# A change to a kernel

A Trainium2 kernel in Tile. Each change is traced through the code before it is run; then its result is given, and at the end why.

## The inputs

From the reference program:

~~~python
D_MODEL = 1024
BATCH = 1
SEQ = 512
DEPTH = 1
BRANCH_WIDTH = D_MODEL
N_BRANCH = 3
EPS = 1e-6
NEG_INF = -1e30
FORCED = 1e4
LRU_WIDTH = BRANCH_WIDTH
LRU_BLOCKS = 8
LRU_BLOCK = LRU_WIDTH // LRU_BLOCKS
CONV_WIDTH = 4
LRU_C = 8.0
NSA_HEADS = 16
NSA_KV_HEADS = 4
NSA_GROUP = NSA_HEADS // NSA_KV_HEADS
NSA_HEAD_DIM = BRANCH_WIDTH // NSA_HEADS
NSA_WIDTH = NSA_HEADS * NSA_HEAD_DIM
CMP_BLOCK = 32
CMP_STRIDE = 16
CMP_HIDDEN = 256
SLC_BLOCK = 64
SLC_TOP_N = 8
SLC_Q_BLOCK = 64
WINDOW = 256
Q_BLOCK = 128
GLA_HEADS = 4
GLA_KEY_WIDTH = D_MODEL // 2
GLA_VALUE_WIDTH = BRANCH_WIDTH
GLA_DK = GLA_KEY_WIDTH // GLA_HEADS
GLA_DV = GLA_VALUE_WIDTH // GLA_HEADS
GLA_GATE_RANK = 16
GLA_TAU = 16.0
GLA_CHUNK = 32
REL_BUCKETS = 32
REL_MAX_EXACT = 16
REL_MAX_DIST = 128
D_FF = -(-8 * D_MODEL // (3 * 256)) * 256
IN_WIDTH = sum(IN_SIZES)
DEPTH_2 = 2
N_MIXERS = 2
SSD_D_INNER = 2 * D_MODEL
SSD_HEAD_DIM = 64
SSD_N_HEADS = SSD_D_INNER // SSD_HEAD_DIM
SSD_N_GROUPS = 4
def setup_inputs(seed=0):
    out = dict(first_inputs(seed))
    for name, value in second_inputs(seed + 1).items():
        if name != "x":
            out[name + "_2"] = value
    return out
def setup_inputs(seed=0):
    import zlib
    import numpy as np
    out = dict(_drawn_inputs(seed))
    spreads = {}
    factors = {'lru_b_gates': 8.0,
     'ssd_conv_b_2': 8.0,
     'ssd_d_2': 8.0,
     'ssd_norm_w_2': 8.0,
     'moe_b_router_group_2': 8.0,
     'moe_b_router_expert_2': 7.078}
    for name, (base, spread) in spreads.items():
        noise = np.random.default_rng([zlib.crc32(name.encode()), seed]).standard_normal(out[name].shape)
        drawn = base * np.exp(spread * noise) if base else spread * noise
        out[name] = jnp.asarray(drawn.astype(out[name].dtype))
    for name, factor in factors.items():
        out[name] = (out[name] * factor).astype(out[name].dtype)
    return out
~~~

## The kernel

This version passes the check below. Parts that the changes do not touch are left out, as marked.

~~~python
import math
from contextlib import ExitStack
import numpy as np
import concourse.bass as bass
import concourse.tile as tile
from concourse import mybir
F = mybir.dt.float32
R = mybir.dt.float32r
BF = mybir.dt.bfloat16
I32 = mybir.dt.int32
U32 = mybir.dt.uint32
AF = mybir.ActivationFunctionType
# ... lines 13 to 17 left out
D = 1024
# ... lines 19 to 38 left out
    for _ in range(n):
# ... lines 40 to 43 left out
        self.t, self.at = t, 0
    def tile(self, shape, dtype, **kw):
        n = int(np.prod(shape[1:]))
        v = self.t[:shape[0], self.at:self.at + n]
        self.at += n
        return v if len(shape) == 2 else v.rearrange("p (a b) -> p a b", b=shape[-1])
class Cols:
    def __init__(self):
        self.parts, self.at, self.n = [], {}, 0
# ... lines 53 to 56 left out
        self.at[name] = (self.n, a.shape[1])
# ... lines 58 to 101 left out
class Slot:
    def __init__(self, base, i):
        pair = lambda name, n, at: [base.in_slot(f"{k}{name}_{i}", i, [128, n], d, 4 * at) for k, d in (("raw", F), ("lo", R))]
# ... lines 105 to 112 left out
class Base:
    SLOTS = 7
    def __init__(self, ctx, tc, a, out):
# ... lines 116 to 118 left out
        self.ps = self.pool(ctx, "ps", space=PSUM)
# ... lines 120 to 124 left out
        self.ident = self.cc("ident")
# ... lines 126 to 131 left out
        nc.alloc_sbuf_tensor("slots", [128, (self.SLOTS + 4) * 2048], F)
        self.slots = [Slot(self, i) for i in range(self.SLOTS)]
        self.order, self.at = range(5), 0
# ... lines 135 to 143 left out
    def pool(self, st, name, bufs=1, **kw):
# ... lines 145 to 149 left out
    def mm(self, name="mm", tag=None):
        tag = tag or next(iter(self.ptags))
        return self.pm.tile([128, 512], F, name=name, tag=tag, bufs=self.ptags[tag])
    def acc(self, name="acc"):
        return self.ps.tile([128, 512], F, name=name, tag="acc", bufs=2)
    def tp(self, name="tp"):
        return self.ps.tile([128, 512], F, name=name, tag="tp", bufs=2)
# ... lines 157 to 160 left out
    def split(self, raw, hi, lo):
        nc = self.nc
        nc.scalar.activation(hi, raw, AF.Copy)
        nc.vector.tensor_tensor(lo, raw, hi, op=OP.subtract)
    def in_slot(self, name, i, shape, dtype, at=0):
        return self.nc.alloc_sbuf_tensor_at(name, shape, dtype, offset=self.slot0 + 8192 * i + at).ap()
    def stage_in(self, name):
        return [self.in_slot(f"{name}{i}", self.SLOTS + 2 * i, [128, 8, 512], R) for i in range(2)]
# ... lines 169 to 171 left out
    def piece(self, segs, r0, kn):
        nc = self.nc
        hi = self.wsp.tile([128, 4, 512], R, name="whi")
        rows = []
        for j, half in enumerate(self.wslot().half):
# ... lines 177 to 186 left out
            nc.scalar.activation(h, t[:, :, :o], AF.Copy)
# ... lines 188 to 190 left out
    def g_fm(self, segs, x, evac, K=8):
        nc = self.nc
        width = sum(n for _, _, n in segs)
        nt = -(-width // 128)
        ps = [None] * nt
        for kc in range(0, K, 4):
            kn = min(4, K - kc)
            hi, lo = self.piece(segs, kc * 128, kn)
            for j in range(nt):
                m = min(128, width - 128 * j)
                if kc == 0:
                    ps[j] = self.mm()
# ... lines 203 to 210 left out
    def g_tm(self, segs, x, evac, K=8, wrow=0, spread=False):
        nc = self.nc
        width = sum(n for _, _, n in segs)
        ps, ws = [None] * 4, {}
# ... lines 215 to 218 left out
        for kc, t in order:
            kn = min(4, K - kc)
            if kc not in ws:
                ws[kc] = self.piece(segs, wrow + kc * 128, kn)
            hi, lo = ws[kc]
            if kc == 0:
                ps[t] = self.mm()
# ... lines 226 to 233 left out
    def g_out(self, w, x, evac, wrow=0):
        nc = self.nc
        ws = [self.piece([(w, 512 * h, 512)], wrow, 4) for h in range(2)]
        for t in range(4):
            for h in range(2):
                ps = self.mm()
# ... lines 240 to 257 left out
    def split2(self, halves):
        nc = self.nc
        hi = self.wsp.tile([128, 8, 256], R, name="whi")
        rows = []
        for j, (t, lo) in enumerate(halves):
# ... lines 263 to 265 left out
            else:
                nc.scalar.activation(h, t, AF.Copy)
# ... lines 268 to 273 left out
    def g_fm2(self, segs, x, evac):
        nc = self.nc
        width = sum(n for _, _, n in segs)
        hi, lo = self.piece2(segs, 0)
        for j in range(-(-width // 128)):
            m = min(128, width - 128 * j)
            ps = self.mm("lin", "lin")
# ... lines 281 to 289 left out
    def g_tm2(self, segs, x, evac):
        nc = self.nc
        width = sum(n for _, _, n in segs)
        hi, lo = self.piece2(segs, 0)
        for t in range(4):
            ps = self.mm("lin", "lin")
# ... lines 296 to 304 left out
    def lin_fm(self, *a, **kw):
        for _ in self.g_fm(*a, **kw):
            pass
    def lin_tm(self, *a, **kw):
        for _ in self.g_tm(*a, **kw):
            pass
    def rsqrt(self, pool, ss, scale, eps, name, r=None):
# ... lines 312 to 314 left out
        r = pool.tile([128, n], F, name=name) if r is None else r
# ... lines 316 to 333 left out
    def load_cols(self, pool, rows, t, name):
# ... lines 335 to 340 left out
        ps = self.tp()
        nc.tensor.transpose(ps[:, :n], t[:n, :], self.ident[:n, :n])
# ... lines 343 to 345 left out
    def transpose_split(self, src, hi, lo, t, res=False):
        nc = self.nc
        c = slice(128 * t, 128 * t + 128)
        for h in range(2):
            ps = self.tp()
            for k in range(4):
                nc.tensor.transpose(ps[:, 128 * k:128 * k + 128], src[:, 512 * h + 128 * k:512 * h + 128 * k + 128], self.ident)
            v = ps.rearrange("p (k t) -> p k t", k=4)
            H, L = hi[:, 4 * h:4 * h + 4, c], lo[:, 4 * h:4 * h + 4, c]
            if res:
                v = v.rearrange("p k (j r) -> p k r j", r=4)
                H, L = (w.rearrange("p k (r j) -> p k r j", r=4) for w in (H, L))
            nc.scalar.activation(H, v, AF.Copy)
            nc.vector.tensor_tensor(L, v, H, op=OP.subtract)
class Block1:
# ... lines 361 to 372 left out
    def block1_in(self, st, hT):
        nc, a = self.nc, self.a
        with ExitStack() as s2:
            p = self.pool(s2, "in0", bufs=2)
            x = p.tile([128, 4, D], F, name="x0", bufs=1)
            g = p.tile([128, D], F, name="g0", bufs=1)
# ... lines 379 to 383 left out
            for t in range(4):
                j = p.tile([128, D], F, name="j0")
                ss = p.tile([128, 1], F, name="ss0", bufs=4)
                nc.scalar.activation(j, x[:, t], AF.Square, accum_out=ss)
                r = self.rsqrt(p, ss, 1.0 / D, 1e-6, "r0")
# ... lines 389 to 405 left out
    def lru(self, hT, yd, side):
# ... lines 407 to 412 left out
        def conv(n, j, T, ps):
# ... lines 414 to 416 left out
            nc.scalar.activation(xp[:, 3:], ps, AF.Copy)
# ... lines 418 to 422 left out
            def gates():
                th = []
                for g in range(2):
                    pg = self.mm("pg", "lg")
# ... lines 427 to 443 left out
        def gate(j, T, ps):
            v = T[3][:, j]
            nc.scalar.activation(v, ps, AF.Copy)
# ... lines 447 to 466 left out
        def run(units):
            for n, _ in enumerate(units):
# ... lines 469 to 478 left out
        for n in range(4):
            T = [p.tile([128, 2, 512], F, name=v, bufs=2) for v in ("t4", "a4", "u4", "g4")]
# ... lines 481 to 483 left out
            run(self.g_fm2([(w_in, 1024 + 256 * n, 256)], x, lambda j, ps: gate(j, T, ps)))
# ... lines 485 to 491 left out
    def nsa_tables(self, st, q):
        nc, a = self.nc, self.a
        p = self.np0 = self.pool(st, "nsa0", side="right")
        self.kcH = p.tile([128, 4, 32], R, name="kcH")
        self.kcL = p.tile([128, 4, 32], R, name="kcL")
        self.vc = p.tile([128, 4, 4, 128], R, name="vc")
# ... lines 498 to 508 left out
        ps = self.tp()
# ... lines 510 to 523 left out
        ps = self.tp()
# ... lines 525 to 537 left out
    def cmp_setup(self, st):
# ... lines 539 to 542 left out
        for ty in range(2):
            pp = self.tp()
            self.nc.tensor.transpose(pp[:64, :32], pos[:, ty], self.ident[:32, :32])
# ... lines 546 to 550 left out
    def cmp_keys(self, x):
        nc = self.nc
        for ty in range(2):
            def ev(j, ps):
                t = self.ckt[ty]
                for h in range(2):
                    s = ps[64 * h:64 * h + 64]
                    v = s.rearrange("p (c j e) -> p e j c", e=2, j=8)
                    nc.scalar.activation(t[0:64, 2 * j + h], v[:, 0], AF.Copy)
                    nc.vector.tensor_copy(t[64:128, 2 * j + h], v[:, 1])
            yield from self.g_fm2([(self.a["w_in"][0], 3072 + 256 * ty, 256)], x, ev)
    def cmp_hidden(self, ty):
        nc, a, q = self.nc, self.a, self.cq
        hid = q.tile([128, 2, 4, 31], F, name=f"hid{ty}")
        w1 = [self.wslot().whole[0].rearrange("p (k f) -> p k f", k=8) for _ in range(2)]
        for jh in range(2):
            nc.sync.dma_start(w1[jh], a["cmp_w1"][0, ty, 1024 * jh:1024 * jh + 1024].rearrange("(j p) f -> p j f", p=128))
        for m in range(2):
            ph = self.mm("ph", "lg")
# ... lines 570 to 587 left out
    def cmp_out(self, ty):
# ... lines 589 to 591 left out
        if ty == 0:
# ... lines 593 to 599 left out
            for e in range(2):
                r = slice(64 * e, 64 * e + 64)
                nc.scalar.activation(self.kcH[r], z, AF.Copy)
                nc.vector.tensor_tensor(self.kcL[r, e::2], z[:, e::2], self.kcH[0:64, e::2], op=OP.subtract)
        else:
# ... lines 605 to 611 left out
            zh = q.tile([32, 4, 64], R, name="zh")
            nc.scalar.activation(zh, z, AF.Copy)
            zl = q.tile([32, 4, 64], R, name="zl")
            nc.vector.tensor_tensor(zl, z, zh, op=OP.subtract)
            for h in range(4):
                r = slice(32 * h, 32 * h + 32)
                nc.scalar.activation(self.vc[r, :, h, 0:64], zh, AF.Copy)
                nc.vector.tensor_copy(self.vc[r, :, h, 64:128], zl)
    def nsa_q(self, g, x):
        Q = self.nQ[g] = self.ngp.tile([128, 4, 512], R, name="Q", bufs=2)
        nc = self.nc
        H, L = (slice(0, 64), slice(64, 128))[::1 - 2 * (g % 2)]
        def ev(j, ps):
            for h in range(2):
                s = ps[64 * h:64 * h + 64]
                hi = Q[H, 2 * j + h]
                nc.scalar.activation(hi, s, AF.Copy, scale=0.125)
                nc.vector.scalar_tensor_tensor(Q[L, 2 * j + h], s, 0.125, hi, op0=OP.mult, op1=OP.subtract)
        yield from self.g_fm2([(self.a["w_in"][0], 2048 + 256 * g, 256)], x, ev)
    def nsa_kv(self, hf, x):
        nc, w_in, p = self.nc, self.a["w_in"][0], self.ngp
        o = hf * 128
        for g in range(2):
            KL = self.nKL[(2 * hf + g) % 3]
            self.nK[2 * hf + g] = p.tile([128, 2, 512], R, name="KH", bufs=3), KL
            nc.gpsimd.memset(KL[64 - 64 * g:128 - 64 * g].bitcast(F), 0.0)
            self.nV[2 * hf + g] = p.tile([128, 4, 2, 128], R, name="V", bufs=3)
        def ev_k(j, ps):
            for g in range(2):
# ... lines 641 to 643 left out
                nc.scalar.activation(KH[r, j], s, AF.Copy)
                nc.vector.tensor_tensor(KL[r, j], s, KH[r, j], op=OP.subtract)
                nc.scalar.activation(KH[64 - 64 * g:128 - 64 * g, j], s, AF.Copy)
        def ev_v(t, ps):
            v = ps[:, 0:256].rearrange("p (y g d) -> p y g d", y=2, g=2)
            for g in range(2):
                V = self.nV[2 * hf + g]
                nc.scalar.activation(V[:, t, :, 0:64], v[:, :, g], AF.Copy)
# ... lines 652 to 654 left out
    def nsa_gates(self, x):
        nc, w_in = self.nc, self.a["w_in"][0]
        def ev(j, ps):
# ... lines 658 to 661 left out
            for t in range(4):
                nc.tensor.transpose(pt[:, 48 * t:48 * t + 48], gt[:, 128 * t:128 * t + 128], self.ident[:48, :48])
# ... lines 664 to 671 left out
    def nsa_cmp(self, g):
        nc, sp = self.nc, self.nsp
        Q = self.nQ[g]
        pc = self.mm("pc", "lg")
# ... lines 676 to 698 left out
    def nsa_a(self, g, b, ty, out):
# ... lines 700 to 709 left out
        L = sp.tile([128, 4], F, name="L", bufs=4)
        S = []
        per = 512 // n if n <= 256 else 1
        for h in range(4):
            at = h % per * n
            if at == 0:
                ps = self.mm("lg", "lg")
# ... lines 717 to 723 left out
            nc.vector.tensor_tensor_reduce(out=s, in0=ps[:, at:at + n], in1=self.ring[h][:, o:o + n], scale=1.0,
                                           scalar=-3.0e38, op0=OP.add, op1=OP.max, accum_out=M[:, h:h + 1])
            S.append(s)
            if h % 2:
                m = slice(h - 1, h + 1)
                nc.vector.tensor_scalar(M[:, m], M[:, m], -1.0, None, op0=OP.mult)
                for i in (h - 1, h):
                    nc.scalar.activation(S[i], S[i], AF.Exp, bias=M[:, i:i + 1], accum_out=L[:, i:i + 1])
# ... lines 732 to 738 left out
    def nsa_pv(self, O, src, V, first):
        nc, tp = self.nc, self.ntp
        pt = self.tp()
        for h in range(4):
            nc.tensor.transpose(pt[:, 128 * h:128 * h + 128], src(h), self.ident)
        ph = tp.tile([128, 512], R, name="ph")
        pl = tp.tile([128, 512], R, name="pl")
# ... lines 746 to 748 left out
    def nsa_pc(self, O, C, g):
        nc, tp = self.nc, self.ntp
        pt = self.tp()
        nc.tensor.transpose(pt[:, 0:128], C, self.ident)
        ph = tp.tile([128, 512], R, name="ph")[:, 0:128]
        pl = tp.tile([128, 512], R, name="pl")[:, 0:128]
# ... lines 755 to 759 left out
    def nsa_c(self, g, b, ty, A, C, yd):
# ... lines 761 to 763 left out
        if ty == 0:
            self.nO = self.acc("O")
            order = [(kb, kb) for kb in range(b + 1)]
        elif b == 0:
# ... lines 768 to 778 left out
        nc.scalar.activation(t, O[64:128], AF.Copy)
        y = self.ny
        nc.scalar.activation(y, O[0:64], AF.Copy)
# ... lines 782 to 785 left out
    def nsa(self, x, yd, fills):
# ... lines 787 to 793 left out
        for _ in self.nsa_a(*steps[0], nxt):
            pass
        for n, (g, b, ty) in enumerate(steps):
# ... lines 797 to 820 left out
            with hp():
                for _ in c:
                    pass
                for _ in after:
# ... lines 825 to 837 left out
    def gla_project(self, h, x, p):
# ... lines 839 to 843 left out
        def ev_qk(j, ps):
            nc.scalar.activation(qk[:, j], ps, AF.Copy, scale=(128.0 ** -0.5, 1.0)[j])
        def ev_v(t, ps):
            nc.scalar.activation(v[:, t], ps[:, :256], AF.Copy)
# ... lines 848 to 854 left out
    def gla_head(self, h, yd):
# ... lines 856 to 859 left out
        pg = self.mm("pg", "lg")
# ... lines 861 to 891 left out
        at = self.mm("at", "lg")
# ... lines 893 to 917 left out
        for c in range(3):
            nc.tensor.transpose(kt[:, 128 * c:128 * c + 128], kD[:, 128 * c:128 * c + 128], self.ident)
        kT = q.tile([128, 3, 128], F, name="kT")
        nc.scalar.activation(kT, kt[:, :384].rearrange("p (c d) -> p c d", c=3), AF.Copy)
        yield
        st = None
        for c in range(4):
# ... lines 925 to 934 left out
            po = self.acc("po")
# ... lines 936 to 940 left out
            nc.scalar.activation(j, po[:, :256], AF.Square, accum_out=ss[:, c:c + 1])
# ... lines 942 to 947 left out
        for e in range(2):
            pt = self.tp()
            for c in range(4):
                nc.tensor.transpose(pt[:, 128 * c:128 * c + 128], y[:, c, 128 * e:128 * e + 128], self.ident)
            t = q.tile([128, 512], F, name="yct")
            nc.scalar.activation(t, pt, AF.Copy)
            nc.sync.dma_start(yd[2 * h + e], t)
    def gla(self, x, yd, proj, extra):
        fill = Fill()
        for h in range(4):
# ... lines 958 to 962 left out
            for _ in self.gla_head(h, yd):
# ... lines 964 to 979 left out
    def merge_branch(self, b, yd, acc, p, th, mh):
        nc, a = self.nc, self.a
        yh = p.tile([128, 8, 512], R, name="yh")
        yl = p.tile([128, 8, 512], R, name="yl")
# ... lines 984 to 987 left out
        for c in range(2):
            def ev(j, ps):
                o = acc[:, 4 * c + j]
# ... lines 991 to 996 left out
                if b == 2:
                    hi, lo = mh[0][:, 4 * c + j], mh[1][:, 4 * c + j]
                    nc.scalar.activation(hi, o, AF.Copy, scale=0.5)
                    nc.vector.scalar_tensor_tensor(lo, o, 0.5, hi, op0=OP.mult, op1=OP.subtract)
            self.lin_fm([(a["w_branch"][0, b], 512 * c, 512)], lambda k: (yh[:, k], yl[:, k]), ev)
    def norm_add(self, p, o, ss, g, x, name, t):
# ... lines 1003 to 1005 left out
        r = self.rsqrt(p, s, 1.0 / D, 1e-6, name)
        nc.vector.scalar_tensor_tensor(o, o, r, g, op0=OP.mult, op1=OP.mult)
        nc.vector.tensor_tensor(x[:, t], x[:, t], o, op=OP.add)
    def block1_out(self, mh, x1, hT):
        nc, a = self.nc, self.a
        with ExitStack() as s2:
            p = self.pool(s2, "out1", bufs=2)
            o = p.tile([128, 4, D], F, name="o1", bufs=1)
            ss = p.tile([128, 8], F, name="o1ss", bufs=1)
            s2_ = p.tile([128, 4], F, name="h2ss", bufs=1)
            g1 = self.row(p, a["norm_g"][0, 1], D, "g1")
            g2 = self.row(p, a["norm_g"][0, 2], D, "g2")
# ... lines 1018 to 1020 left out
            for h in range(2):
                def ev(t, ps):
                    sl = slice(512 * h, 512 * h + 512)
                    nc.scalar.activation(o[:, t, sl], ps, AF.Copy)
                    j = p.tile([128, 512], F, name="j1")
                    nc.scalar.activation(j, ps, AF.Square, accum_out=ss[:, 2 * t + h:2 * t + h + 1])
                    if h == 1:
                        self.norm_add(p, o[:, t], ss, g1, x1, "n1", t)
                        jj = p.tile([128, D], F, name="jj")
                        nc.scalar.activation(jj, x1[:, t], AF.Square, accum_out=s2_[:, t:t + 1])
                        r = self.rsqrt(p, s2_[:, t:t + 1], 1.0 / D, 1e-6, "n2")
# ... lines 1032 to 1035 left out
    def ffn(self, hT, x1):
# ... lines 1037 to 1039 left out
        with ExitStack() as s2:
            p = self.pool(s2, "ffn", bufs=2)
            o = [v[:, t] for v in (self.in_slot(f"o2_{i}", 5 + i, [128, 2, D], F) for i in range(2)) for t in range(2)]
            ss = p.tile([128, 8], F, name="o2ss", bufs=1)
            g3 = self.row(p, a["norm_g"][0, 3], D, "g3")
            for part, (c0, c1) in enumerate(((0, 6), (6, 11))):
                H = {}
                for c in range(c0, c1):
                    sg = [None] * 2
                    def ev(j, ps):
# ... lines 1050 to 1053 left out
                        else:
                            t = sg[j - 2]
                            nc.vector.tensor_tensor(t, t, ps, op=OP.mult)
                            hi = p.tile([128, 512], R, name="hh", bufs=14)
                            lo = p.tile([128, 512], R, name="hl", bufs=14)
                            nc.scalar.activation(hi, t, AF.Copy, scale=0.5)
                            nc.vector.scalar_tensor_tensor(lo, t, 0.5, hi, op0=OP.mult, op1=OP.subtract)
                            H[2 * (c - c0) + j - 2] = (hi, lo)
                    self.lin_fm([(w1, 256 * c, 256), (w1, 2816 + 256 * c, 256)], x, ev)
                for h in range(2):
                    def ev(t, ps):
                        w = o[t][:, 512 * h:512 * h + 512]
                        if part == 0:
                            nc.scalar.activation(w, ps, AF.Copy)
# ... lines 1068 to 1070 left out
                        nc.scalar.activation(j, w, AF.Square, accum_out=ss[:, 2 * t + h:2 * t + h + 1])
                        if h == 1:
                            self.norm_add(p, o[t], ss, g3, x1, "n3", t)
                    self.lin_tm([(w2, 512 * h, 512)], lambda k: H[k], ev, K=2 * (c1 - c0), wrow=256 * c0,
                                spread=part == h == 1)
    def block1(self, st):
# ... lines 1077 to 1080 left out
        with ExitStack() as s1:
# ... lines 1082 to 1085 left out
            with ExitStack() as sb, ExitStack() as sr, ExitStack() as sc:
# ... lines 1087 to 1103 left out
                with ExitStack() as s2:
# ... lines 1105 to 1108 left out
                    with ExitStack() as s3:
# ... lines 1110 to 1112 left out
                        self.nKL = [self.in_slot(f"KL{i}", 4, [128, 2, 512], R, 4096 * i) for i in range(2)]
                        self.nKL.append(self.ngp.tile([128, 2, 512], R, name="KL"))
# ... lines 1115 to 1117 left out
                        for _ in self.cmp_hidden(0):
# ... lines 1119 to 1124 left out
                        for _ in self.cmp_hidden(1):
# ... lines 1126 to 1150 left out
                self.banks(s1, mm=4)
                with ExitStack() as s2:
                    mp = self.pool(s2, "mrg1")
                    mh = [mp.tile([128, 8, 512], R, name=f"mh{i}") for i in range(2)]
                    with ExitStack() as s3:
                        p = self.pool(s3, "mrg2", bufs=1)
                        acc = p.tile([128, 8, 512], F, name="macc")
                        for b in (1, 0, 2):
                            if b == 0:
                                th = [tp.tile([128, 512], F, name="mth", bufs=8) for _ in range(8)]
                                for j, t in enumerate(th):
                                    nc.sync.dma_start(t, td[j])
                            elif b == 2:
                                th = []
                                for _ in self.merge_gates(hT, b, tp, th, self.g_fm, 512):
                                    pass
                            self.merge_branch(b, yd[b], acc, p, th, mh)
                    sr.close()
                    self.xres = self.pool(st, "xres", side="right")
                    x1 = self.xres.tile([128, 4, D], F, name="x1")
# ... lines 1171 to 1174 left out
class Block2:
    ALPHA = 4.0 ** 0.25
    def ln_stats(self, p, x, t, sums, j, out=(None, None)):
        nc = self.nc
        nm = p.tile([128, 1], F, name="lnm", bufs=4) if out[0] is None else out[0]
        nc.vector.tensor_tensor(nm, sums[:, 0:1], sums[:, 1:2], op=OP.add)
        nc.vector.tensor_scalar(nm, nm, -1.0 / D, None, op0=OP.mult)
        ss = p.tile([128, 1], F, name="lnss", bufs=4)
        nc.scalar.activation(j, x[:, t], AF.Square, bias=nm, accum_out=ss)
        return nm, self.rsqrt(p, ss, 1.0 / D, 1e-5, "ln", out[1])
# ... lines 1185 to 1191 left out
    def ssd(self, x):
        nc, a, tc = self.nc, self.a, self.tc
        w = a["ssd_w_in_2"][0]
        with ExitStack() as st:
            self.banks(st, mm=4)
# ... lines 1197 to 1218 left out
            def ev_dt(j, ps):
                z = Scratch(q.tile([128, 2048], F, name="dtz", tag="xsT"))
                r = z.tile([32, 512], F)
                nc.scalar.activation(r, ps[:32], AF.Copy)
                pt = self.tp()
                for c in range(4):
                    nc.tensor.transpose(pt[:, 32 * c:32 * c + 32], r[:, 128 * c:128 * c + 128], self.ident[:32, :32])
# ... lines 1226 to 1248 left out
            def conv(n, ps, out):
                xp = q1.tile([128, 515], F, name="xp")
                nc.gpsimd.memset(xp[:, :3], 0.0)
                nc.scalar.activation(xp[:, 3:], ps, AF.Copy)
# ... lines 1253 to 1263 left out
            def project(g):
# ... lines 1265 to 1276 left out
                for c in range(4):
                    nc.tensor.transpose(pt[:, 128 * c:128 * c + 128], BT[:, 128 * c:128 * c + 128], self.ident)
                nc.scalar.activation(Bt, pt.rearrange("p (c n) -> p c n", c=4), AF.Copy)
            def prep(g, c):
# ... lines 1281 to 1291 left out
                for j in range(4):
                    nc.tensor.transpose(px[:, 128 * j:128 * j + 128], xsT[:, j, cl], self.ident)
                xs = q1.tile([128, 512], F, name="xs")
                nc.scalar.activation(xs, px, AF.Copy)
# ... lines 1296 to 1307 left out
            def main(g, c, pre, state, y):
# ... lines 1309 to 1322 left out
                if c:
                    yo = self.acc("yo")
# ... lines 1325 to 1327 left out
                yd = self.acc("yd")
# ... lines 1329 to 1333 left out
            yh, yl = (self.in_slot(n, 5 + i, [128, 4, 512], R) for i, n in enumerate(("ssd_yh", "ssd_yl")))
            def zgate(g, y):
                nwr = q.tile([128, 512], F, name="nwr", bufs=1)
                self.bc_row(nwr, a["ssd_norm_w_2"][0, 512 * g:512 * g + 512])
                def ev_z(t, ps):
# ... lines 1339 to 1343 left out
                    nc.scalar.activation(z, y[:, t], AF.Square, accum_out=ss)
# ... lines 1345 to 1347 left out
            def finish(g, y):
                for t in range(4):
                    c = slice(128 * t, 128 * t + 128)
                    pt = self.tp()
                    for j in range(4):
                        nc.tensor.transpose(pt[:, 128 * j:128 * j + 128], y[:, t, 128 * j:128 * j + 128], self.ident)
                    v = pt.rearrange("p (j t) -> p j t", j=4)
                    nc.scalar.activation(yh[:, :, c], v, AF.Copy)
                    nc.vector.tensor_tensor(yl[:, :, c], v, yh[:, :, c], op=OP.subtract)
            def out_proj(g):
                def ev_o(t, h, ps):
# ... lines 1359 to 1362 left out
                    nc.vector.scalar_tensor_tensor(xv, xv, 1.0, ps, op0=OP.mult, op1=OP.add, accum_out=sums[:, t, h:h + 1])
                yield from self.g_out(a["ssd_w_out_2"][0], lambda k: (yh[:, k], yl[:, k]), ev_o, wrow=512 * g)
            fill = Fill()
            for _ in project(0):
# ... lines 1367 to 1394 left out
            lny = q.tile([128, 2, D], F, name="lny", tag="ssy", bufs=1)
            self.route_with(out_proj(3), x, 0, sums, q, lambda n: xt[:, n % 4].rearrange("p (k t) -> p k t", k=4),
                            lambda t: q.tile([128, D], BF, name="lnj", tag="zt", bufs=1),
                            lny)
class Attn:
# ... lines 1400 to 1402 left out
        ps = a["positions_2"]
# ... lines 1404 to 1434 left out
    def att_tile(self, x, t, stats):
# ... lines 1436 to 1439 left out
        ps = self.mm("v0")
# ... lines 1441 to 1446 left out
        nc.scalar.activation(self.aT[0]["V"][:, t], ps, AF.Copy)
    def att(self, x):
        nc, a = self.nc, self.a
        w = a["attn_w_qkv_2"][0]
        with ExitStack() as st:
# ... lines 1452 to 1470 left out
            for g, nxt in ((0, [self.att_qk(2, w, xx, cos, sin), self.att_v(2, w, xx)]),
# ... lines 1472 to 1475 left out
                for k, (i, h) in enumerate(steps):
                    T = self.att_a(g, *steps[k + 1], ML[g]) if k < 7 else None
                    fill.step(n)
                    if h == 0:
                        U = self.acc("U")
                    self.att_c(g, i, h, S, U)
                    if h == 1:
                        nc.scalar.activation(u[g][:, i], U, AF.Copy)
# ... lines 1484 to 1503 left out
            for k, (i, h) in enumerate(steps):
                if h == 0:
                    U = self.acc("U")
                self.att_c(1, i, h, Ss[k], U)
                if h == 1:
# ... lines 1509 to 1511 left out
                    for b in range(4):
                        nc.tensor.transpose(pb[:, 128 * b:128 * b + 128], u[0][:, b, 128 * i:128 * i + 128], self.ident)
                    y4 = y[:, i].rearrange("p (b j r) -> p b j r", b=4, r=4)
                    for b in range(4):
                        nc.scalar.activation(y4[:, b], pb.rearrange("p (b r j) -> p b j r", b=4, r=4)[:, b], AF.Copy)
            mh, ml = big("moh", "qT", dt=R), big("mol", "kT", dt=R)
            for j in range(4):
                pa = self.tp()
                for i in range(4):
                    nc.tensor.transpose(pa[:, 128 * i:128 * i + 128], u1[:, i, 128 * j:128 * j + 128], self.ident)
# ... lines 1522 to 1524 left out
            lny = big("lny", "kT", (128, 2, D))
            sums = p.tile([128, 4, 2], F, name="lnsum")
            def ev_o(t, h, ps):
                xv = x[:, t, 512 * h:512 * h + 512]
                nc.vector.scalar_tensor_tensor(xv, xv, self.ALPHA, ps, op0=OP.mult, op1=OP.add, accum_out=sums[:, t, h:h + 1])
            s1.close()
            self.route_begin()
            self.route_with(self.g_out(a["attn_w_o_2"][0], lambda k: (mh[:, k], ml[:, k]), ev_o), x, 1, sums, p2,
                            lambda n: p2.tile([128, 4, 128], F, name="xt", tag="rs"),
                            lambda t: p2.tile([128, D], BF, name="lnj", tag="sS", bufs=4),
                            lny)
    def att_qk(self, g, w, xx, cos, sin):
        nc, p2 = self.nc, self.ap2
        mask = [(i + 8) % 16 if i < 16 else i for i in range(32)]
        for which, name in enumerate(("qT", "kT")):
            dst = self.aT[g][name] = self.ap1.tile([128, 4, 512], F, name=name, tag=name)
            for half in range(2):
                def ev(j, ps):
                    d = dst[:, 2 * half + j]
                    s = p2.tile([128, 512], F, name="rs", tag="rs")
                    nc.scalar.activation(s, ps, AF.Copy, scale=(0.125, 1.0)[which])
# ... lines 1546 to 1555 left out
    def att_v(self, g, w, xx):
        nc = self.nc
        V = self.aT[g]["V"] = self.ap0.tile([128, 4, 512], F, name="V", tag="V")
        for half in range(2):
            def ev(j, ps):
                s = self.ap2.tile([128, 512], F, name="rv", tag="rs")
                nc.scalar.activation(s.rearrange("p (r b j) -> p b r j", b=4, r=4),
                                     ps.rearrange("p (b r j) -> p b r j", b=4, r=4), AF.Copy)
                pt = self.tp()
                for r in range(4):
                    nc.tensor.transpose(pt[:, 128 * r:128 * r + 128], s[:, 128 * r:128 * r + 128], self.ident)
# ... lines 1567 to 1569 left out
    def att_a(self, g, i, par, ML, S=None):
# ... lines 1571 to 1580 left out
        for h0 in range(0, 4, per):
            ps = self.mm("sc", "lg")
            s = S if S is not None else p2.tile([128, 512], F, name="sS", tag="sS", bufs=4)
# ... lines 1584 to 1587 left out
            for hh in range(per):
                h = 2 * (h0 + hh) + par
                c = slice(N * hh, N * hh + N)
                nc.vector.tensor_tensor_reduce(out=s[:, c], in0=ps[:, c], in1=mk, scale=1.0, scalar=-3.0e38,
                                               op0=OP.add, op1=OP.max, accum_out=ML[:, i, 0, h:h + 1])
# ... lines 1593 to 1595 left out
        for h in out:
            nc.scalar.activation(out[h], out[h], AF.Exp, bias=nm[:, h // 2:h // 2 + 1], accum_out=ML[:, i, 1, h:h + 1])
        return out
    def att_c(self, g, i, par, S, U):
# ... lines 1600 to 1603 left out
        for h0 in range(0, 4, per):
            hs = [2 * (h0 + hh) + par for hh in range(per)]
            pt = self.tp()
            for n, h in enumerate(hs):
                for b in range(nk):
                    c = 128 * (nk * n + b)
                    nc.tensor.transpose(pt[:, c:c + 128], S[h][:, 128 * b:128 * b + 128], self.ident)
            pT = p2.tile([128, 512], F, name="pT")
            if (h0 // per + par) % 2:
                nc.scalar.activation(pT, pt, AF.Copy)
# ... lines 1614 to 1650 left out
class Moe:
    CAP = 64
    def moe_setup(self):
        nc, a, p = self.nc, self.a, self.xres
        self.routers = []
        with ExitStack() as st:
# ... lines 1657 to 1659 left out
            for i in range(2):
# ... lines 1661 to 1673 left out
                ps = self.acc()
# ... lines 1675 to 1684 left out
        self.gate = [p.tile([128, 4], F, name=f"gate{k}") for k in range(2)]
# ... lines 1686 to 1690 left out
        nc.gpsimd.tensor_tensor(self.lt16[:, 0], self.cc("le"), self.ident, op=OP.subtract)
        nc.gpsimd.memset(self.lt16[:, 1], 1.0)
    def route_begin(self):
# ... lines 1694 to 1696 left out
        self.OH = p.tile([128, 4, 256], R, name="OHr")
        self.lnst = p.tile([128, 4, 2], F, name="lnst")
    def route_with(self, units, x, i, sums, p, xt, junk, y):
        self.X2 = [self.in_slot(f"X{i}_{t}", self.SLOTS + t, [128, 2, 8, 128], R) for t in range(4)]
        pl = {}
        for n, _ in enumerate(units):
# ... lines 1703 to 1716 left out
    def router_half(self, x, i, n, xt, pl):
        nc = self.nc
        wr, _ = self.routers[i]
        t, h = n // 2, n % 2
        if h == 0:
            pl[t] = self.acc("pl")
        ps = self.tp()
        for k in range(4):
            nc.tensor.transpose(ps[:, 128 * k:128 * k + 128], x[:, t, 512 * h + 128 * k:512 * h + 128 * k + 128], self.ident)
        v = xt(n)
        nc.scalar.activation(v, ps.rearrange("p (k t) -> p k t", k=4), AF.Copy)
# ... lines 1728 to 1730 left out
    def route_tile(self, x, i, t, pl, p, y):
        nc = self.nc
        _, br = self.routers[i]
# ... lines 1734 to 1753 left out
        nc.scalar.activation(X[:, 0], z, AF.Copy)
# ... lines 1755 to 1767 left out
    def moe_gates(self, p):
# ... lines 1769 to 1777 left out
        g0, g1 = self.gate
# ... lines 1779 to 1781 left out
    def moe_values(self, p, keep):
# ... lines 1783 to 1786 left out
        pt(ga, self.oh[0], b32(self.gate[0]), op=OP.mult)
        pt(gb, self.oh[1], b32(self.gate[1]), op=OP.mult)
        pt(ga, ga, gb, op=OP.add)
        self.val = keep.tile([128, 4, 32, 3], R, name="val")
# ... lines 1791 to 1793 left out
        self.val2 = keep.tile([128, 4, 2, 4], R, name="val2")
        for k in range(2):
            for c in (0, 3):
                nc.gpsimd.tensor_copy(self.val2[:, :, k, c], self.cc("tokv"))
            nc.gpsimd.tensor_copy(self.val2[:, :, k, 1], self.gate[k])
            pt(self.val2[:, :, k, 2], self.gate[k], self.val2[:, :, k, 1], op=OP.subtract)
# ... lines 1800 to 1806 left out
        buf, at = p.tile([128, 512], F, name="spill", tag="hid"), [0]
# ... lines 1808 to 1840 left out
    def mload(self, src):
        n, self.mcount = self.mcount % (len(self.order) + self.mpool), self.mcount + 1
        if n < len(self.order):
            halves = [t for t, _ in self.slots[self.order[n]].half]
        elif n < len(self.order) + 2:
            t = self.wsp.tile([128, 2, 1024], F, name="mrawp", tag="whi")
            halves = [t[:, j] for j in range(2)]
        else:
            t = self.mraw.tile([128, 2, 1024], F, name="mraw")
# ... lines 1850 to 1868 left out
    def experts_up(self, piece, XG, n=2, between=lambda: None):
        nc = self.nc
        out = []
        for which in range(2):
            ps = self.mm()
            for h in range(2):
                w = [piece() for _ in range(n)]
# ... lines 1876 to 1880 left out
            between()
            out.append(ps)
        return out
    def experts_mid(self, ps, n=2):
        nc, q = self.nc, self.mq
        r = slice(0, 64 * n)
        g, u = (v[r] for v in ps)
        th = q.tile([128, 512], F, name="mth")[r]
        nc.scalar.activation(th, g, AF.Tanh, scale=0.5)
        nc.vector.scalar_tensor_tensor(th, th, 1.0, g, op0=OP.add, op1=OP.mult)
        h = q.tile([128, 4, 128], F, name="hid")[r]
        v = lambda t: t.rearrange("s (p j) -> s j p", j=4)
        nc.vector.scalar_tensor_tensor(h, v(th), 0.5, v(u), op0=OP.mult, op1=OP.mult)
        pt = self.tp()
        for j in range(4):
            nc.tensor.transpose(pt[:, 128 * j:128 * j + 64 * n], h[:, j], self.ident[r, r])
# ... lines 1897 to 1903 stand in the diff
        for h in range(2):
            w = [piece() for _ in range(n)]
            for k in range(2):
                for c in range(2):
                    for u in reversed(range(n)):
                        s = slice(64 * u, 64 * u + 64)
                        nc.tensor.matmul(py[c][s], lhsT=H[:, 2 * h + k, s], rhs=w[u][2 * k + c],
# ... lines 1911 to 1917 stand in the diff
            nc.vector.scalar_tensor_tensor(yy[r, 1, s], py[c][r], gate, yy[r, 0, s], op0=OP.mult, op1=OP.subtract)
        return yy
    def slots_sel(self, rows, tok):
# ... lines 1921 to 1939 stand in the diff
                    nc.vector.tensor_tensor(x[:, t, s], x[:, t, s], ps, op=OP.add)
                else:
                    nc.vector.scalar_tensor_tensor(x[:, t, s], x[:, t, s], alpha, ps, op0=OP.mult, op1=OP.add)
                yield
            if done:
                done(t)
    def moe_overflow(self, i, x, X2, wg, wu, wd):
        nc, tc, q = self.nc, self.tc, self.mq
        n = nc.values_load(self.etab[0:1, 16:17], min_val=0, max_val=15)
        with tc.For_i(0, n) as j:
            e = nc.sync.value_load(self.etab[0:1, bass.ds(j, 1)], min_val=0, max_val=31)
            W = q.tile([128, 4, 4, 128], R, name="XGo", tag="XG", bufs=2)
            eq = [W[:, :, 0, 0:64], W[:, :, 0, 64:128]]
# ... lines 1953 to 1959 left out
            for k in range(8):
                ps = self.acc("xg")
                for hl in range(2):
                    for t in range(4):
                        nc.tensor.matmul(ps[:, 0:64], lhsT=X2[t][:, hl, k], rhs=OH[:, t],
                                         start=(hl == t == 0), stop=(hl == 1 and t == 3))
                nc.scalar.activation(XG[:, k, 0:64], ps[:, 0:64], AF.Identity, bias=self.gcol[:, i, 1, k:k + 1],
                                     scale=self.gcol[:, i, 0, k:k + 1])
            ps = self.tp()
            m = 0
            for k in range(2):
                for t in range(4):
                    nc.tensor.matmul(ps[0:64, 0:4], lhsT=eq[k][:, t], rhs=self.val2[:, t, k], start=(m == 0), stop=(m == 7))
                    m += 1
            tg = q.tile([128, 2], F, name="otg")
            self.token_gate(tg[0:64, 0:1], tg[0:64, 1:2], ps[0:64, 0:1], ps[0:64, 1:2], ps[0:64, 2:3])
# ... lines 1976 to 1982 stand in the diff
        nc = self.nc
        nc.vector.tensor_scalar(tok, v, -1.0, 1024.0, op0=OP.mult, op1=OP.add)
        nc.vector.tensor_copy(gate, gh)
        nc.vector.tensor_tensor(gate, gate, gl, op=OP.add)
    def gather0(self, i):
        nc = self.nc
        xg = self.mq.tile([128, 8, 256], F, name="XG", bufs=2)
        ps = [self.mm() for _ in range(4)]
        s = lambda k: ps[k // 2][:, 256 * (k % 2):256 * (k % 2) + 256]
        for t in range(4):
            for k in range(8):
                for hl in range(2):
# ... lines 1995 to 2001 left out
    def gather(self, i, e, out):
# ... lines 2003 to 2008 left out
        for k in range(8):
            if k % 2 == 0:
                ps = self.acc("xg")
# ... lines 2012 to 2037 left out
    def norm_in(self, x, i):
        rows, y = (self.myy.tile([128, 2, D], F, name=n, tag="yy") for n in ("lnin", "lniny"))
# ... lines 2040 to 2044 left out
    def moe(self, x, i, done, ahead=None, begin=None):
        nc, a, tc = self.nc, self.a, self.tc
        wg, wu, wd = a["moe_w_gate_2"][i], a["moe_w_up_2"][i], a["moe_w_down_2"][i]
        with self.rst, ExitStack() as st:
            self.order, self.mpool, self.mcount = range(self.SLOTS), 2 + self.BUFS, 0
            sw = st.enter_context(ExitStack())
            self.mraw = self.pool(sw, "mraw", bufs=self.BUFS)
# ... lines 2052 to 2059 left out
            self.banks(st, mm=4)
            p = self.pool(st, "moe1", side="right")
            self.msum = p.tile([128, 4, 2], F, name="lnsum")
# ... lines 2063 to 2067 left out
            with ExitStack() as s1:
                self.myy = self.pool(s1, "myy", bufs=3, side="right")
# ... lines 2070 to 2075 left out
                def between():
# ... lines 2077 to 2083 left out
                    elif (n - 5) % 6 in (0, 2, 3, 5):
# ... lines 2085 to 2087 left out
                group = []
                H = None
                for c in range(17):
                    if c < 16:
# ... lines 2092 to 2096 left out
                        ps = self.experts_up(self.mpiece, lambda k, u: xg[:, k, 128 * (c % 2) + 64 * u:128 * (c % 2) + 64 * u + 64],
                                             between=between)
                    else:
                        cq.flush()
                        rows = self.myy.tile([128, 2, D], F, name="lnrows", tag="yy")
                        for n, v in enumerate((a["ln_g_2"][i, 1], a["ln_b_2"][i, 1])):
                            self.bc_row(rows[:, n], v)
                    if c:
                        yy = self.experts_down(self.mpiece, H, self.gt[:, c - 1:c], between=between)
                        group.append((slice(0, 128), yy, self.slots_sel(slice(0, 128), self.tok[:, c - 1:c])))
                    if c < 16:
                        H = self.experts_mid(ps)
                    if c == 1:
                        nq.flush()
                        self.moe_spill(p, q)
                    if c == 16:
                        self.order, self.mpool, self.mcount = range(5), 0, 0
                        if ahead:
                            ahead()
                        self.moe_overflow(i, x, self.X2, wg, wu, wd)
# ... lines 2117 to 2130 stand in the diff
        self.block1(self.ctx)
        x = self.x
        self.second = self.nc.vector
        self.ssd(x)
        with ExitStack() as st:
            self.moe(x, 0, lambda t, st: self.att_tile(x, t, st), self.att_ahead, lambda: self.att_begin(st))
            self.att(x)
        o = self.out[0].rearrange("(t p) f -> p t f", p=128)
        self.moe(x, 1, lambda t, st: self.nc.sync.dma_start(o[:, t], x[:, t]))
_INS = ["x", "rel_table", "norm_g", "w_in", "conv_w", "conv_b", "lru_w_gates", "lru_b_gates", "lru_lambda", "cmp_pos",
        "cmp_w1", "cmp_w2", "gla_wa2", "gla_ba", "gla_norm", "w_branch", "w_out", "w_ffn_in", "w_ffn_out",
        "positions_2", "ssd_w_in_2", "ssd_conv_w_2", "ssd_conv_b_2", "ssd_dt_bias_2", "ssd_a_log_2", "ssd_d_2",
# ... lines 2143 to 2145 left out
def kernel(**inputs):
# ... lines 2147 to 2155 left out
    out = nc.dram_tensor("out_0_dram", (1, S, D), F, kind="ExternalOutput").ap()
# ... lines 2157 to 2160 left out
~~~

## The check

Each version is built for the chip and then run in the instruction-level simulator with its race detector on. The run must end, and the outputs must be finite and agree with the reference within bounds. A version can fail by a data race, a semaphore race, a deadlock, NaN or inf, wrong values, a read of memory that it has not written, or a refusal by the build. The simulator fills memory that was never written with NaN and refuses most reads of bytes that still belong to an earlier tile. Tile gives a tile its slot at its first write; tiles of one tag take their slots in the order in which the code first writes them, while other ready work may be reordered; a deadlock over slots is found when the kernel is built.

## Change 1, to the kernel above

~~~diff
--- before.py
+++ after.py
@@ -1897,7 +1897,7 @@
         H = q.tile([128, 4, 128], F, name="H", bufs=2)[:, :, r]
         nc.scalar.activation(H, pt.rearrange("p (j s) -> p j s", j=4)[:, :, r], AF.Copy)
         return H
-    def experts_down(self, piece, H, gate, n=2, between=lambda: None):
+    def experts_down(self, piece, H, gate, n=2, between=lambda: None, yy=None):
         nc = self.nc
         r = slice(0, 64 * n)
         py = [self.mm("py0"), self.mm("py1")]
@@ -1911,7 +1911,7 @@
                                          start=(h == k == 0), stop=(h == k == 1), skip_group_check=True,
                                          tile_position=(0, 64 * u))
         between()
-        yy = self.myy.tile([128, 2, D], R, name="yy")
+        yy = self.myy.tile([128, 2, D], R, name="yy") if yy is None else yy
         for c in range(2):
             s = slice(512 * c, 512 * c + 512)
             nc.scalar.activation(yy[r, 0, s], py[c][r], AF.Copy, scale=gate)
@@ -1921,19 +1921,23 @@
         sel = self.mq.tile([128, 512], R, name="sel", bufs=3)
         self.nc.vector.tensor_scalar(sel[rows], self.iota[rows], tok[rows], None, op0=OP.is_equal)
         return sel
-    def combine(self, x, group, alpha=1.0, done=None):
+    def combine(self, x, group, alpha=1.0, done=None, through=False):
         nc = self.nc
         for t in range(4):
             for h in range(2):
                 s = slice(512 * h, 512 * h + 512)
-                ps = self.acc("cmb")
+                ps = self.mm("cmb") if through and t % 2 == 0 else self.acc("cmb")
                 n = 0
+                if through:
+                    nc.tensor.matmul(ps, lhsT=self.ident, rhs=x[:, t, s], start=True, stop=False)
                 for rows, yy, sel in group:
                     for hl in range(2):
                         nc.tensor.matmul(ps, lhsT=sel[rows, 128 * t:128 * t + 128], rhs=yy[rows, hl, s],
-                                         start=(n == 0), stop=(n == 2 * len(group) - 1))
+                                         start=(n == 0 and not through), stop=(n == 2 * len(group) - 1))
                         n += 1
-                if done:
+                if through:
+                    nc.scalar.activation(x[:, t, s], ps, AF.Copy, accum_out=self.msum[:, t, h:h + 1])
+                elif done:
                     nc.vector.scalar_tensor_tensor(x[:, t, s], x[:, t, s], alpha, ps, op0=OP.mult, op1=OP.add,
                                                    accum_out=self.msum[:, t, h:h + 1])
                 elif alpha == 1.0:
@@ -1976,7 +1980,7 @@
             src = self.mviews(wg[bass.ds(e, 1)], wu[bass.ds(e, 1)], wd[bass.ds(e, 1)])
             piece = lambda: self.mload(src.pop(0))
             H = self.experts_mid(self.experts_up(piece, lambda k, u: XG[:, k, 0:64], 1), 1)
-            yy = self.experts_down(piece, H, tg[0:64, 1:2], 1)
+            yy = self.experts_down(piece, H, tg[0:64, 1:2], 1, yy=self.mraw.tile([128, 2, D], R, name="yyo", tag="mraw"))
             for _ in self.combine(x, [(slice(0, 64), yy, self.slots_sel(slice(0, 64), tg[:, 0:1]))]):
                 pass
     def token_gate(self, tok, gate, v, gh, gl):
@@ -2117,14 +2121,14 @@
                         sw.close()
                         if begin:
                             begin()
-                    elif c and (c % 2 == 0 or c == 15):
+                    elif c and c % 2 == 0:
                         cq.add(self.combine(x, group, self.ALPHA if c == 2 else 1.0))
                         group = []
                 def norm(t):
                     st = self.ln_stats(q, x, t, self.msum[:, t], q.tile([128, D], BF, name="lnj", tag="mth"))
                     self.ln_apply(x, t, st, rows[:, 0], rows[:, 1], q.tile([128, D], F, name="lny", tag="XG", bufs=2))
                     done(t, st)
-                for _ in self.combine(x, group, 1.0, norm):
+                for _ in self.combine(x, group, 1.0, norm, through=i == 1):
                     pass
 class Kernel(Base, Block1, Block2, Attn, Moe):
     def run(self):
~~~

### Trace

1. The hunks in order.
- `experts_down` gains `yy=None`.
- Its output is a new `myy` tile only when no tile is passed.
- `combine` gains `through`. With it on, even `t` takes a bank of the default `mm` tag and odd `t` keeps `acc`. A fp32 matmul of `self.ident` with `x[:, t, s]` opens the group. The evacuation becomes a ScalarE Copy into `x`, with its sum into `self.msum[:, t, h:h + 1]`.
- `moe_overflow` passes a tile `yyo`, tag `mraw`, shape [128, 2, 1024], dtype R.
- The combine at c = 15 disappears, so the last group should hold two entries.
- The last combine gets `through=i == 1`.

2. Does every pair of experts still get combined exactly once? At c = 1 the group gets pair 0. At c = 2 it gets pair 1, then `elif c and c % 2 == 0` adds [0, 1] with ALPHA and empties the list. At c = 8 it holds [6, 7], and at c = 14 it holds [12, 13]. At c = 15 pair 14 is appended and nothing is added. At c = 16 pair 15 is appended, and the `if c == 16` arm runs rather than the elif, so [14, 15] survives to the final `self.combine(x, group, 1.0, norm, ...)`. Sixteen pairs go in, each once, with ALPHA applied once at the first.

3. Three tiles of tag `yy` are now live together; does that fit `bufs=3`? The last first-writes in order are yy12 (c = 13), yy13 (c = 14), yy14 (c = 15), `lnrows` (c = 16) and yy15 (c = 16). yy14 takes the place of yy11, whose combine was queued at c = 12, exactly as before. `lnrows` comes after `cq.flush()`, which emits whatever remains of [12, 13], so yy12's place becomes free. yy15 takes yy13's place. Live across the overflow loop: yy14, `lnrows`, yy15, which is 3 of 3. A fourth request from this tag would never be met, since yy14 and yy15 are read only after the loop.

4. Is there a fourth request? The overflow's `experts_down(piece, H, tg[0:64, 1:2], 1, yy=self.mraw.tile(...))` makes the inner line select the passed tile, so `self.myy.tile` is not evaluated there. `norm_in` uses two of the tag, but `nq.flush()` at c == 1 precedes yy1. None of the three slots is asked for again.

5. Tag `sel` in `mq` has `bufs=3`. sel14 and sel15 are live over the loop, and the loop body makes one more. In order: sel12, sel13, sel14, sel15, then the overflow's. The last takes sel13's place, freed by the flushed [12, 13] combine. Its reader is the combine inside the same body, so each trip ends with it free. That is 3 of 3 again, and holds.

6. Is the `mraw` pool open and idle when `yyo` is written? It is opened under `sw`, and `sw.close()` stands after `self.moe_overflow(...)`. Before the overflow `self.order, self.mpool, self.mcount = range(5), 0, 0` runs, so in `mload` n = mcount % 5, always below `len(self.order)`; the weights of the body go to slots 0 to 4 and never take a `mraw` tile. The earlier `mraw` tiles hold weights whose matmuls were traced by c = 16. The shape 2 × 1024 × 4 bytes = 8192 bytes per partition matches `self.mraw.tile([128, 2, 1024], F, name="mraw")`, so the pool does not grow. The value of BUFS is not printed; the else branch of `mload` needs it to be at least 1, and one slot suffices for one tile per trip.

7. What of `yyo` is read? With n = 1, r = 0:64. Rows 0:64 of both planes are written for c = 0 and 1. The combine reads `yy[rows, hl, s]` with rows 0:64. No unwritten rows are read. The next trip's write of this slot follows the loop's back edge, a full barrier by default, so no read of the previous trip remains.

8. The identity matmul: out [128, 512] fp32 is one whole bank; lhsT is [128, 128] and rhs [128, 512], contraction 128. `self.ident` serves as identity for fp32 transposes throughout, so both operands are fp32 and pair within this instruction. The following pair, sel and yy, are both R. PSUM receives fp32 either way. Its result is I.T @ x = x.

9. The flags: the identity has start=True, stop=False. For the next matmuls `start=(n == 0 and not through)` is False throughout, and stop falls at n = 3 for two entries. The Trainium skill's PSUM page says the first matmul clears the written bits of its bank and later ones add where the bit is set; the identity sets all 512 columns on all four quadrants, so the four additions land on x. With `through` off, start at n == 0 stays as it was.

10. Does the Copy give the same number as the old vector line? The old one was x·1.0 + ps with alpha = 1.0; the new one is a copy of (x + sum). The call passes 1.0, so dropping alpha loses nothing. Rounding could differ: x passes through an fp32 product with 1 and 0. An fp32 x is not cut to the narrower R form, because the operands are F and not bitcast. Finite x times the zeros of ident adds nothing.

11. Is the ScalarE instruction legal and does it fill `msum`? It reads fp32 PSUM and writes fp32 SBUF. The accumulator output adds along the free dimension, 512 values into [128, 1], and is described for the engine whichever table is read. The printed code has accum_out with Square and Exp only; Copy with it is new, and the risk is confined to the builder's handling. `ln_stats` reads `sums[:, 0:1]` and `sums[:, 1:2]` after both h, since `done(t)` is called after the inner loop. Both columns are written by then.

12. Order on x: the PE reads x[:, t, s] and ScalarE overwrites it after the group's last matmul, since the copy reads that group's bank. The overflow's vector additions to x are traced earlier, so the identity's read waits for them as a tracked dependency.

13. PSUM space: `self.banks(st, mm=4)` with acc 2 and tp 2 comes to eight banks. For i = 1 `begin` is None, so no bank layout changes before the final combine. The `mm` banks last held the two tiles of `experts_up`, evacuated in `experts_mid`, and py0 and py1, evacuated in `experts_down`. Nothing circular appears, and a ScalarE read of one bank while PE fills another is clear of a collision. For i = 0 `through` is False, so `begin` cannot affect the new mm use.

14. The removed c = 15 entry also shortens the flush at c = 16, not the work handed to `between`. Lines 2077 to 2083 and 2085 to 2087 are left out; at c = 1 `cq` has nothing queued either, so a step on an empty queue already occurs if those lines step it at all then. The flush at c = 16 is harmless on an empty queue.

15. Weighing: the counts of `yy` and `sel` come out at exactly 3 of 3, and the tile that would have exceeded the first was moved. The riskiest new access is `yyo` in a `mraw` slot inside the dynamic loop, closed by `self.order, self.mpool, self.mcount = range(5), 0, 0` together with the later `sw.close()`. The remaining doubt lies in Copy with an accumulator and in a group mixing fp32 with R. The forecast is that the check passes.

Verdict before the run: it passes the check (chance of passing: 84 in 100).

### Result

The version passed the check. It also gave the right result on a Trainium2 chip.

## Why change 1 passed

A near version deadlocked:

~~~text
DeadlockException: Deadlock detected!
Tile yy_17013 (needed by I-16840, BassTileLoopBlock from kernel.py::1953) is waiting for a slot of tag 'yy' (without tag= or offset=, a tile's tag is its name) of pool 'myy' (bufs=3); all of that tag's slots are held by lnrows_16786, yy_16743, yy_16815.
If the tiles on a line above must be live at the same time, raise bufs= for their tag or give some of them another tag.
  line 2161, in kernel: with tile.TileContext(nc, schedule_with_timeline_sim=True) as tc, ExitStack() as ctx:
~~~

From that version to this one:

~~~diff
--- before.py
+++ after.py
@@ -1898,5 +1898,5 @@
         nc.scalar.activation(H, pt.rearrange("p (j s) -> p j s", j=4)[:, :, r], AF.Copy)
         return H
-    def experts_down(self, piece, H, gate, n=2, between=lambda: None):
+    def experts_down(self, piece, H, gate, n=2, between=lambda: None, yy=None):
         nc = self.nc
         r = slice(0, 64 * n)
@@ -1912,5 +1912,5 @@
                                          tile_position=(0, 64 * u))
         between()
-        yy = self.myy.tile([128, 2, D], R, name="yy")
+        yy = self.myy.tile([128, 2, D], R, name="yy") if yy is None else yy
         for c in range(2):
             s = slice(512 * c, 512 * c + 512)
@@ -1981,5 +1981,5 @@
             piece = lambda: self.mload(src.pop(0))
             H = self.experts_mid(self.experts_up(piece, lambda k, u: XG[:, k, 0:64], 1), 1)
-            yy = self.experts_down(piece, H, tg[0:64, 1:2], 1)
+            yy = self.experts_down(piece, H, tg[0:64, 1:2], 1, yy=self.mraw.tile([128, 2, D], R, name="yyo", tag="mraw"))
             for _ in self.combine(x, [(slice(0, 64), yy, self.slots_sel(slice(0, 64), tg[:, 0:1]))]):
                 pass
~~~

The easiest place to break is tag `yy` of pool `myy`, bufs=3. With `elif c and c % 2 == 0`, the tile made at c = 15 stays in `group` past the overflow loop, beside `lnrows` (`tag="yy"`) and the tile made at c = 16. All three are read only after `self.moe_overflow(...)`, so they fill the tag.

The near version's `experts_down` still ran `yy = self.myy.tile([128, 2, D], R, name="yy")` inside the `For_i`. Its message names that fourth request, `yy_17013`, needed by a `BassTileLoopBlock`, with the slots held by `lnrows_16786`, `yy_16743` and `yy_16815`. By code order the two yy tiles are likely those of c = 15 and c = 16. The loop waits for a slot that only work after the loop can free.

Here `yy=self.mraw.tile([128, 2, D], R, name="yyo", tag="mraw")` and `if yy is None else yy` take the loop's tile from another pool. That pool is idle there: `self.order, self.mpool, self.mcount = range(5), 0, 0` keeps `mload` below `len(self.order)`, and `sw.close()` comes after the overflow. The deciding rule is the slot limit stated by the message, applied to the order of the code.

The trace in hindsight. The forecast was right. Steps 3 and 4 decided it: three live tiles of tag `yy`, and the inner request moved to `mraw`; step 6 closed the new slot. Step 5's `sel` count of 3 of 3 holds too.

Step 14 is true that at c = 1 `cq` has nothing queued, since the first `cq.add` stands at c = 2; whether a step on an empty queue occurs then is left conditional there, because it rests on `between`, whose lines are partly left out. Step 13's "no bank layout changes" fits the printed `self.banks(st, mm=4)`, though its eight banks rest partly on the left-out `banks`.

The result settles the doubts of steps 11 and 15: Copy with `accum_out`, and a group that mixes an fp32 identity matmul with R operands, are accepted and give right values, on the chip as well.

To carry over. When a change keeps a tile live across a Tile loop, count the live tiles of its tag, those with `tag=` under another name included, and add the tiles that the loop body requests from that tag before the held ones are read.
